# A change to a kernel

A Trainium2 kernel in Tile. Each change is traced through the code before it is run; then its result is given, and at the end why.

## The inputs

From the reference program:

~~~python
D_MODEL = 1024
BATCH = 1
SEQ = 256
DEPTH = 2
CTX_LEN = 256
GRID_W = 64
ROPE_DIM = 32
ROPE_BASE = 10000.0
DA_HEADS = 6
DA_QK = ROPE_DIM
DA_V = 2 * DA_QK
NA_HEADS = 6
NA_DIM = 64
NA_KH = 8
NA_KW = 16
MLA_HEADS = 4
MLA_Q_RANK = 256
MLA_KV_RANK = 128
MLA_NOPE = 64
MLA_ROPE = ROPE_DIM
MLA_V = 64
MIX_WIDTH = DA_HEADS * DA_V + NA_HEADS * NA_DIM + MLA_HEADS * MLA_V
SPLITS = (DA_HEADS * 2 * DA_QK, DA_HEADS * 2 * DA_QK, DA_HEADS * DA_V,
          NA_HEADS * NA_DIM, NA_HEADS * NA_DIM, NA_HEADS * NA_DIM,
          MLA_Q_RANK, MLA_KV_RANK, MLA_ROPE)
W_IN_COLS = sum(SPLITS)
SPLIT_POINTS = tuple(int(v) for v in np.cumsum(SPLITS)[:-1])
DA_SCALE = DA_QK ** -0.5
NA_SCALE = NA_DIM ** -0.5
MLA_SCALE = (MLA_NOPE + MLA_ROPE) ** -0.5
D_FF = 2816
CONV_W = 3
Q_BLOCK = 128
LN_EPS = 1e-6
NEG_INF = -1e30
DEEPNORM_ALPHA = (2 * DEPTH) ** 0.25
DEEPNORM_BETA = (8 * DEPTH) ** -0.25
kernel_name = "hybrid_diffmla_natten_convffn_dit"
~~~

The reference program's inputs, by name, type and shape:

~~~text
x: float32 [1, 256, 1024]
c: float32 [1, 1024]
ctx: float32 [1, 256, 1024]
c_ctx: float32 [1024]
w_ada: float32 [2, 1024, 6144]
b_ada: float32 [2, 6144]
w_in: float32 [2, 1024, 2720]
lam_q1: float32 [2, 32]
lam_k1: float32 [2, 32]
lam_q2: float32 [2, 32]
lam_k2: float32 [2, 32]
diff_norm_w: float32 [2, 64]
na_rpb: float32 [2, 6, 15, 31]
mla_q_norm_w: float32 [2, 256]
mla_kv_norm_w: float32 [2, 128]
w_uq: float32 [2, 256, 384]
w_ukv: float32 [2, 128, 512]
w_out: float32 [2, 1024, 1024]
ln1_g: float32 [2, 1024]
ln1_b: float32 [2, 1024]
w_up: float32 [2, 1024, 5632]
conv_w: float32 [2, 3, 5632]
conv_b: float32 [2, 5632]
w_down: float32 [2, 2816, 1024]
ln2_g: float32 [2, 1024]
ln2_b: float32 [2, 1024]
~~~

## The kernel

This version passes the check below. Parts that the changes do not touch are left out, as marked.

~~~python
import math
from contextlib import ExitStack
import numpy as np
import concourse.bass as bass
import concourse.tile as tile
from concourse import mybir
F32 = mybir.dt.float32
F32R = mybir.dt.float32r
AF = mybir.ActivationFunctionType
ALU = mybir.AluOpType
AX = mybir.AxisListType
PSUM = bass.MemoryType.PSUM
L = 2
D = 1024
KD = 8
SEQ = 256
GRID_W = 64
D_FF = 2816
NFF = 22
HA, HB, HC = 6, 6, 4
EPS = 1e-6
ALPHA = (2 * L) ** 0.25
A_SCALE = 32 ** -0.5
B_SCALE = 64 ** -0.5
C_SCALE = 96 ** -0.5
NEG = -1e30
CTX, LAT = slice(0, 256), slice(256, 512)
ROT = [16 * (i // 16) + (i % 16 + 8) % 16 for i in range(32)]
CORE = (("qf",), ("hl",), ("vm",), ("sq",), ("pT",), ("rpb",), ("p1",), ("rot",),
        ("cosk", "sink", "bones", "ones", "m01", "mneg"), ("st", "stq", "stk"), ("p0",), ("vt",))
ORDERS = ("v0 ck cq v1 mk aq0 mq ak1 bq2 C1 ak0 aq1 C0 aq2 A0 bk1 ak2 A1 bk2 bq1 A2 bk0 bq0 v2 B2 B0 W3 B1 W0 W1",
          "cq v0 ck v1 mq aq1 mk aq2 ak0 ak1 C0 aq0 C1 ak2 f A1 bq0 bk1 A0 bk0 bk2 bq1 A2 bq2 v2 B0 B1 W3 W1 B2 W0")
EARLY = (0, 4)
PF = 3
DP = (2, 1)
RX = 4
RING = 8
XB = (2, 2, 2, 3)
HMB = (2, 2, 3, 2)
PRE = ((0, 1),)
EF = (12, 13, 14)
NMOD = (1, 0, 5, 1, 5)
DEFER = ((2, 4), (1, 3))
class Slices:
    def __init__(self, ap, ring):
        self.ap, self.ring = ap, ring
    def raw(self, n):
        self.ring.append(self.ring.pop(0))
        return self.ring[-1]
    def tile(self, shape, dt, tag=None, name=None, bufs=1):
        o = {"ac0": 0, "ac1": 1024, "bada": 2048}[tag]
        return self.ap[:, o:o + shape[1]]
class Pools:
    def __init__(self, groups):
        self.groups = groups
    def tile(self, shape, dt, tag=None, name=None, bufs=1):
        key = tag or name
        for pl, keys in self.groups:
            if key in keys:
                return pl.tile(shape, dt, tag=key, name=name, bufs=bufs)
        raise KeyError(key)
def build(nc, tc, st, I, out):
    P = 128
    def pool(stack, name, side="left"):
        return stack.enter_context(tc.tile_pool(name=name, bufs=1, side=side, reuse_waits="tile"))
    const = pool(st, "const")
    sm = st.enter_context(tc.tile_pool(name="sm", bufs=8))
    wp = pool(st, "wp")
    tmp = pool(st, "tmp")
    h1 = pool(st, "h1")
    ps = st.enter_context(tc.tile_pool(name="ps", bufs=1, space=PSUM))
    dp = st.enter_context(tc.tile_pool(name="dp", bufs=1, space=bass.MemoryType.DRAM))
    V, S, G, T = nc.vector, nc.scalar, nc.gpsimd, nc.tensor
    def bank(tag, bufs):
        return ps.tile([P, 512], F32, tag=tag, name=tag, bufs=bufs)
    def acc():
        return bank("acc", 3)
    def adap():
        return bank("ada", 1)
    def scp():
        return bank("sc", 2)
    def tpp():
        return bank("tp", 2)
    def load(dst, src):
        nc.sync.dma_start(out=dst, in_=src)
    def wraw(n):
        return wp.tile([P, n], F32, tag="raw", name="raw", bufs=4)
    def wsplit(src, n, pl=None, tag="", bufs=3, ring=False):
        raw = pl.tile([P, n], F32, tag="raw" + tag, name="raw", bufs=1) if pl and bufs == 1 and not ring else wraw(n)
        load(raw, src)
        pl = pl or wp
        hi = pl.tile([P, n], F32R, tag="whi" + tag, name="whi", bufs=bufs)
        lo = pl.tile([P, n], F32R, tag="wlo" + tag, name="wlo", bufs=bufs)
        S.copy(hi, raw)
        V.tensor_tensor(lo, raw, hi.bitcast(F32), ALU.subtract)
        return hi, lo
    def split_from(src, hi, lo):
        S.copy(hi, src)
        V.tensor_tensor(lo, src, hi.bitcast(F32), ALU.subtract)
    def split_scaled(src, hi, lo, scale):
        S.mul(hi, src, scale)
        V.scalar_tensor_tensor(lo, src, scale, hi.bitcast(F32), ALU.mult, ALU.subtract)
    def mm3(o, lh, ll, rh, rl, first, last):
        T.matmul(o, lhsT=lh, rhs=rh, start=first, stop=False)
        T.matmul(o, lhsT=lh, rhs=rl, start=False, stop=False)
        return T.matmul(o, lhsT=ll, rhs=rh, start=False, stop=last).ins
    def f_mm(po, w, k0, ks, c, first, last):
        for k in ks:
            r = mm3(po[:, c], w[0][:, k - k0, :], w[1][:, k - k0, :], hT["hi"][:, k, c], hT["lo"][:, k, c],
                    first and k == ks[0], last and k == ks[-1])
        return r
    def v_mm(po, w, ks, pr, e, first, last):
        tok = slice(256 * pr + 128 * e, 256 * pr + 128 * e + 128)
        for k in ks:
            hi, lo = w[k // 4]
            r = mm3(po[:, 256 * e:256 * e + 256], hT["hi"][:, k, tok], hT["lo"][:, k, tok],
                    hi[:, k % 4, :], lo[:, k % 4, :], first and k == ks[0], last and k == ks[-1])
        return r
    def vk_cols(l, k0, n):
        return I["w_vk"][l, :, 288 * k0:288 * (k0 + n)]
    def kview(w, k):
        return [a.rearrange("p (k c) -> p k c", k=k) for a in w]
    LO, HI = list(range(4)), list(range(4, KD))
    early = {}
    cT = const.tile([P, KD, 2], F32, name="cT")
    load(cT, I["cT"])
    ident = const.tile([P, P], F32, name="ident")
    load(ident, I["ident"])
    scT = const.tile([P, KD, 32], F32, name="scT")
# ... lines 130 to 133 left out
    mhalf = const.tile([P, 1], F32, name="mhalf")
    V.memset(mhalf, -0.5)
    epsc = const.tile([P, 1], F32, name="epsc")
    V.memset(epsc, EPS)
    K = {}
    def load_consts():
        K["nrm"] = const.tile([P, L, 4], F32, name="nrm")
        load(K["nrm"], I["nrm"])
        K["lamv"] = const.tile([P, L, 4, 32], F32, name="lamv")
        load(K["lamv"].rearrange("p l a b -> p (l a b)"), I["lamv"].partition_broadcast(P))
    def load_tables(ap):
        for n, w in (("cosk", 256), ("sink", 256),
                     ("bones", 128), ("ones", 128), ("m01", 64), ("mneg", 64)):
            K[n] = ap.tile([P, w], F32, name=n)
            load(K[n], I[n])
    ROUNDS = {"e0": (0, 128), "e1": (256, 128), "e2": (512, 128), "e3": (768, 128), "a0": (0, 256), "a1": (512, 256), "b": (2048, 512), "c": (4096, 256), "d": (5120, 256)}
    adaT = {}
    garow = {}
    def ada_w(l, r, k, h, raw=wraw):
        c0 = ROUNDS[r][0]
        raw = raw(1024) if l or r == "d" else next_slot()
        src = I["w_ada"][l, k * P:(k + 1) * P]
        if r[0] == "a":
            src = src[:, 0:2048].rearrange("p (v s c) -> p s v c", v=2, s=2)[:, c0 // 512]
            load(raw.rearrange("p (v c) -> p v c", v=2), src)
        else:
            load(raw, src[:, c0 + 1024 * h:c0 + 1024 * h + 1024])
        return raw
    def ada_vec(l, r, ap, conds):
        w = ROUNDS[r][1]
        nh = w // 256
        po = None
        for h in range(nh):
            ac = [ap.tile([P, 1024], F32, tag=f"ac{c}", name="ac", bufs=1) for c in conds]
            for k in range(KD):
# ... lines 169 to 175 left out
                yield
            po = po or tpp()
            for c in conds:
                for g in range(4):
                    T.matmul(po[32 * g:32 * g + 32, 256 * h:256 * h + 256], lhsT=sel[c],
                             rhs=ac[c][:, 256 * g:256 * g + 256],
                             start=(c == conds[0] and h == 0), stop=(c == conds[-1] and h == nh - 1), tile_position=(0, 32 * g))
        ada_fin(l, r, po, ap, ("bada", "ac0", 1024))
    def ada(l, r):
        po = adap()
        nh = ROUNDS[r][1] // 256
        for k in range(KD):
            for h in range(nh):
                raw = ada_w(l, r, k, h)
                for g in range(4):
                    T.matmul(po[32 * g:32 * g + 32, 256 * h:256 * h + 256], lhsT=scT[:, k, :],
                             rhs=raw[:, 256 * g:256 * g + 256],
                             start=(k == 0 and h == 0), stop=(k == KD - 1 and h == nh - 1), tile_position=(0, 32 * g))
                yield
        ada_fin(l, r, po, tmp)
    def ada_fin(l, r, po, pl, tags=("bada", "adarow", 512), bt=None):
        w = ROUNDS[r][1]
        if bt is None:
            bt = pl.tile([P, 512], F32, tag=tags[0], name="bada", bufs=1)[:, 0:w]
            load(bt, I["b_ada_" + r][l])
        row = pl.tile([P, tags[2]], F32, tag=tags[1], name="adarow", bufs=1)[:, 0:w]
        V.tensor_tensor(row, po[:, 0:w], bt, ALU.add)
        ni = w // 128
        if r != "d":
            pt = tpp()
            for i in range(ni):
                T.transpose(pt[:, 128 * i:128 * i + 128], row[:, 128 * i:128 * i + 128], ident)
            at = const.tile([P, 2, 4, ni], F32, tag="adaT" + r, name="adaT" + r, bufs=2)
            V.tensor_copy(at, pt[:, 0:w].rearrange("p (i j w) -> p w j i", i=ni, j=4)[:, 0:2])
            if r[0] in "ae":
                V.tensor_scalar_add(at[:, :, 2:4, :], at[:, :, 2:4, :], 1.0)
# ... lines 212 to 214 left out
        if r in "bd":
            scr = dp.tile([2, D], F32, tag="scr" + r, name="scr", bufs=2)
# ... lines 217 to 220 left out
    def pump(n):
        while n and pend:
            try:
                next(pend[0])
                n -= 1
            except StopIteration:
                pend.pop(0)
    def flush():
        while pend:
            pump(1)
    def shift_scale(l, ffn, k, c):
        def col(r, j, i):
            return adaT[l, r][:, c, j, i:i + 1]
        if not ffn and l == 0:
            return col(f"e{k // 2}", k % 2, 0), col(f"e{k // 2}", 2 + k % 2, 0)
        if not ffn:
            r = f"a{k // 4}"
            return col(r, k % 4 // 2, k % 2), col(r, 2 + k % 4 // 2, k % 2)
        return col("b", k // 2, 2 + k % 2), col("c", k // 2, k % 2)
    def gate_row(l, r, cond, j, slot):
        t = tmp.tile([P, 512], F32, tag=("bada", "adarow")[slot], name="gate", bufs=1)
        load(t, garow[l, r][cond, 512 * j:512 * j + 512].partition_broadcast(P))
        return t
    def lnrow(pl, name, l):
        t = pl.tile([P, D], F32, tag=name, name=name, bufs=1)
        load(t, I[name][l].partition_broadcast(P))
        return t
    hT = {"last": silu_c}
    def half_stats(src, j, sb=None):
        sb = sb or sm.tile([P, 2, 6], F32, tag="bn", name="bn")
        V.bn_stats(sb[:, j, :], src[:, 512 * j:512 * j + 512])
        return sb
    def stats(src, sb=None):
        sb = half_stats(src, 1, sb or half_stats(src, 0))
        mv = sm.tile([P, 4], F32, tag="mv", name="mv")
        V.bn_aggr(mv[:, 0:2], sb)
        V.tensor_scalar_add(mv[:, 2:3], mv[:, 1:2], EPS)
        rs = sm.tile([P, 2], F32, tag="rs", name="rs")
        hT["pow"] = G.tensor_tensor(rs[:, 0:1], mv[:, 2:3], mhalf, ALU.pow).ins
        return mv, rs
    def centred(src, sums, pl, jt):
        junk = pl.tile([P, 512], F32, tag=jt, name="junk", bufs=1 + (jt == "xn")).bitcast(mybir.dt.bfloat16)
        mv = sm.tile([P, 4], F32, tag="mv", name="mv")
        hT["nm"] = V.tensor_scalar(mv[:, 0:1], sums[0], sums[1], -1.0 / D, ALU.add, ALU.mult).ins
        hT["ac"] = S.activation(junk, src, AF.Square, bias=mv[:, 0:1], accum_out=mv[:, 1:2]).ins
        V.tensor_scalar(mv[:, 2:3], mv[:, 1:2], 1.0 / D, EPS, ALU.mult, ALU.add)
        rs = sm.tile([P, 2], F32, tag="rs", name="rs")
        hT["pow"] = G.tensor_tensor(rs[:, 0:1], mv[:, 2:3], mhalf, ALU.pow).ins
        return mv, rs
    def shift(mv, rs):
        V.scalar_tensor_tensor(rs[:, 1:2], mv[:, 0:1], -1.0, rs[:, 0:1], ALU.mult, ALU.mult)
    def new_h():
        hT["hi"] = h1.tile([P, KD, 512], F32R, tag="hi", name="hhi")
        hT["lo"] = h1.tile([P, KD, 512], F32R, tag="lo", name="hlo")
    def modulated(lp, l, ffn, t, src, normed=False, gs=((0, 4), (4, 4)), sums=None):
        cond = 1 if t < 2 else 0
        if not normed:
            mv, rs = sums
            V.tensor_tensor(rs[:, 1:2], mv[:, 0:1], rs[:, 0:1], ALU.mult)
        for k0, n in gs:
            xs = src[:, 128 * k0:128 * (k0 + n)]
            if normed:
                xn = xs
            else:
                xn = lp.tile([P, 512], F32, tag="xn", name="xn", bufs=XB[l + 2 * ffn])
                G.tensor_scalar(xn, xs, rs[:, 0:1], rs[:, 1:2], ALU.mult, ALU.add)
            pt = tpp()
            for i in range(n):
                T.transpose(pt[:, 128 * i:128 * i + 128], xn[:, 128 * i:128 * i + 128], ident)
            h = lp.tile([P, 4, 128], F32, tag="hmod", name="hmod", bufs=2 if normed else HMB[l + 2 * ffn])[:, 0:n, :]
            nm = NMOD[0 if normed else 1 + l + 2 * ffn]
            if nm > 4:
                nm = 4 if (k0 == 4) == (nm == 5) else 0
            for i in range(n):
                sh, scl = shift_scale(l, ffn, k0 + i, cond)
                if i >= nm:
                    S.activation(h[:, i, :], pt[:, 128 * i:128 * i + 128], AF.Identity, scale=scl, bias=sh)
                else:
                    V.tensor_scalar(h[:, i, :], pt[:, 128 * i:128 * i + 128], scl, sh, ALU.mult, ALU.add)
            hi = hT["hi"][:, k0:k0 + n, 128 * t:128 * t + 128]
            lo = hT["lo"][:, k0:k0 + n, 128 * t:128 * t + 128]
            hT["mod"] = S.copy(hi, h).ins
            V.tensor_tensor(lo, h, hi.bitcast(F32), ALU.subtract)
    def proj(w, cols, m=P):
        hi, lo = (a.rearrange("p (k c) -> p k c", k=KD) for a in w)
        po = acc()
        for c in cols:
            for k in range(KD):
                mm3(po[:m, c], hi[:, k, :], lo[:, k, :], hT["hi"][:, k, c], hT["lo"][:, k, c],
                    k == 0, k == KD - 1)
        return po
    def rope(ap, dst, po, p0, p1, cos, sin):
        r = ap.tile([P, 256], F32, tag="rot", name="rot", bufs=2)
        V.stream_shuffle(r[p0:p1], po[p0:p1, LAT], ROT)
        V.tensor_tensor(r[p0:p1], r[p0:p1], sin[p0:p1], ALU.mult)
        V.tensor_tensor(dst, po[p0:p1, LAT], cos[p0:p1], ALU.mult)
        V.tensor_tensor(dst, dst, r[p0:p1], ALU.add)
    def softmax_rows(sc, nk, ap, tag):
        nm = sm.tile([P, 1], F32, tag="nm", name="nm")
        V.reduce_max(nm, sc[:, 0:nk], axis=AX.X, negate=True)
        p = ap.tile([P, 512], F32, tag=tag, name="p", bufs=2)
        sums = sm.tile([P, 2], F32, tag="sums", name="sums")
        hT["exp"] = S.activation(p[:, 0:nk], sc[:, 0:nk], AF.Exp, bias=nm, accum_out=sums[:, 0:1]).ins
        V.reciprocal(sums[:, 1:2], sums[:, 0:1])
        return p, sums
    def to_pT(ap, p, nk):
        pT = ap.tile([P, 4, 128], F32, tag="pT", name="pT", bufs=4)
        pt = tpp()
        for kc in range(nk // P):
            T.transpose(pt[:, 128 * kc:128 * kc + 128], p[:, 128 * kc:128 * kc + 128], ident)
        S.copy(pT[:, 0:nk // P, :], pt[:, 0:nk].rearrange("p (k q) -> p k q", q=P))
        return pT
    def pv(po, qt, pTs, vt, c0, nk):
        n = nk // P
        for kc in range(n):
            for e in range(2):
                T.matmul(po[64 * e:64 * e + 64, 128 * qt:128 * qt + 128],
                         lhsT=vt[:, kc, c0 + 64 * e:c0 + 64 * e + 64],
                         rhs=pTs[e][:, kc, :], start=(kc == 0), stop=(kc == n - 1), tile_position=(0, 64 * e))
    ALL = slice(0, 512)
    K["res"] = None
    xr = {}
    lst = ExitStack()
    lp = pool(lst, "la0", "right")
    xin = {}
    xn0 = {}
    def load_x(ts):
        for t in ts:
            x = lp.tile([P, D], F32, tag="xin", name="xin", bufs=4)
            src = I["ctx"] if t < 2 else I["x"]
            load(x, src[(t % 2) * P:(t % 2) * P + P, :])
            xin[t] = x
    def norm_x(ts):
        for t in ts:
            mv, rs = stats(xin[t])
            shift(mv, rs)
            S.activation(xin[t], xin[t], AF.Identity, scale=rs[:, 0:1], bias=rs[:, 1:2])
    def next_slot():
        return ring.tile([P, 1024], F32, tag="rawr", name="rawr", bufs=RING)
    def load_round(s):
        raws = [lp.tile([P, 1024], F32, tag="rawx", name="rawx", bufs=RX) if s == 2 else next_slot() for _ in range(4)]
        for kp, raw in enumerate(raws):
            load(raw, I["w_ada_e"][s, kp])
        return raws
    def load_early(s):
        raw = lp.tile([P, 1280], F32, tag="rawe", name="rawe", bufs=2)
        load(raw, I["w_e"][s])
        return raw
    def split_early(raw):
        hi = lp.tile([P, 1280], F32R, tag="ehi", name="ehi", bufs=2)
        lo = lp.tile([P, 1280], F32R, tag="elo", name="elo", bufs=2)
        split_from(raw, hi, lo)
        return kview((hi, lo), 2)
    def ada_round(s, raws):
        po = adap()
        for k in range(KD):
            for g in range(4):
                T.matmul(po[32 * g:32 * g + 32, 0:128], lhsT=scT[:, k, :],
                         rhs=raws[k // 2][:, 512 * (k % 2) + 128 * g:512 * (k % 2) + 128 * g + 128],
                         start=(k == 0), stop=(k == KD - 1), tile_position=(0, 32 * g))
        ada_fin(0, f"e{s}", po, tmp, bt=ebias[:, 128 * s:128 * s + 128])
    def h_chunk(k, groups):
        pt = tpp()
        h = lp.tile([P, 512], F32, tag="hmod", name="hmod", bufs=3)
        for pr in groups:
            for t in (2 * pr, 2 * pr + 1):
                T.transpose(pt[:, 128 * t:128 * t + 128], xin[t][:, 128 * k:128 * k + 128], ident)
        for pr in groups:
            c = slice(256 * pr, 256 * pr + 256)
            sh, scl = shift_scale(0, False, k, 1 - pr)
            S.activation(hT["hi"][:, k, c], pt[:, c], AF.Identity, scale=scl, bias=sh)
            V.tensor_scalar(h[:, c], pt[:, c], scl, sh, ALU.mult, ALU.add)
        c = slice(256 * min(groups), 256 * max(groups) + 256)
        V.tensor_tensor(hT["lo"][:, k, c], h[:, c], hT["hi"][:, k, c].bitcast(F32), ALU.subtract)
    def early_f(n, w, k, cols):
        c0 = 128 * n
        mm3(ef[n][:, cols], w[0][:, k % 2, c0:c0 + 128], w[1][:, k % 2, c0:c0 + 128],
            hT["hi"][:, k, cols], hT["lo"][:, k, cols], k == 0 and cols != CTX, k == KD - 1)
    def early_v(w, k, pr):
        for e in range(2):
            tok = slice(256 * pr + 128 * e, 256 * pr + 128 * e + 128)
            mm3(evb[pr][:, 256 * e:256 * e + 256], hT["hi"][:, k, tok], hT["lo"][:, k, tok],
                w[0][:, k % 2, 384:640], w[1][:, k % 2, 384:640], k == 0 and e == 0, k == KD - 1 and e == 1)
    new_h()
    ring_st = ExitStack()
    ring = pool(ring_st, "ring")
    load_x([2, 3])
    ebias = lp.tile([P, 512], F32, name="ebias")
# ... lines 409 to 417 left out
    for s in range(4):
# ... lines 419 to 429 left out
        if s < 3:
            wes.append(load_early(s + 1))
            raws, nxt = nxt, load_round(s + 2) if s < 2 else None
        if s == 3:
# ... lines 434 to 447 left out
        for k in ks:
            for n in range(len(EF)):
                early_f(n, w, k, ALL)
            if s < 3 and k == ks[0]:
                ada_round(s + 1, raws)
            for pr in (1, 0):
# ... lines 454 to 458 left out
    for l in range(L):
# ... lines 460 to 464 left out
        nq = 256 if last else 512
        q0c = 256 if last else 0
        toks = [2, 3] if last else [2, 3, 0, 1]
        conds = [0] if last else [0, 1]
# ... lines 469 to 473 left out
        pr = sm.tile([P, 2, 32], F32, tag="lampr", name="lampr", bufs=2)
        lam = sm.tile([P, 4], F32, tag="lam", name="lam")
# ... lines 476 to 482 left out
        nw = sm.tile([P, 4], F32, tag="nw", name="nw")
        V.tensor_scalar_mul(nw[:, 0:1], K["nrm"][:, l, 0:1], 1.0 - lam_init)
        V.tensor_scalar_mul(nw[:, 1:3], K["nrm"][:, l, 1:3], C_SCALE)
        core = ExitStack()
        ap = Pools([(pool(core, f"at{l}_{i}", "right"), keys) for i, keys in enumerate(CORE)])
        load_tables(ap)
        vt = ap.tile([P, 4, 800], F32, name="vt")
        vm = ap.tile([P, 4, 256], F32, name="vm")
        def proj_v(u):
            if u == 1:
                return proj_vk()
            c0 = 272 * u
            pos, w, ks, prs = early.pop("v", (None, {}, LO + HI, (1, 0)))
            for kb in sorted({k // 4 for k in ks}):
                w[kb] = w.get(kb) or kview(wsplit(I["w_v"][l, u, kb], 1024), 4)
            for pr in (1, 0):
                if not pos:
                    pump(PF)
                po = pos[pr] if pos else acc()
                for e in range(2):
                    if pr in prs:
                        v_mm(po, w, ks, pr, e, ks[0] == 0, e == 1 or ks[0] == 0)
                S.copy(vt[:, 2 * pr:2 * pr + 2, c0:c0 + 256], po.rearrange("p (t c) -> p t c", t=2))
        def vk_weights():
            vkw.update(early.pop("vk", None) or {k0: kview(wsplit(vk_cols(l, k0, 3), 864), 3) for k0 in (0, 3)})
            raw = wraw(576)
            load(raw, vk_cols(l, 6, 2))
            hi, lo = (st_k().rearrange("p a c -> p (a c)")[:, 0:576] for _ in range(2))
            split_from(raw, hi, lo)
            vkw[6] = kview((hi, lo), 2)
        vkw = {}
        def proj_vk():
            w = vkw
            for t in (2, 3, 0, 1):
                tok = slice(128 * t, 128 * t + 128)
                po = acc() if last and t % 2 else scp()
                for k in range(KD):
                    hi, lo = w[k // 3 * 3]
                    mm3(po[:, 0:288], hT["hi"][:, k, tok], hT["lo"][:, k, tok], hi[:, k % 3, :], lo[:, k % 3, :],
                        k == 0, k == KD - 1)
                pump(PF)
                S.copy(vt[:, t, 256:544], po[:, 0:288])
        def fm(i, cols):
            if i in early:
                po, w, rest = early.pop(i)
                k0 = 0 if w else 4
                w = w or kview(wsplit(I["w_f"][l, i, :, 512:1024], 512), 4)
                for c, ks in rest:
                    f_mm(po, w, k0, ks, c, False, c == CTX)
                return po
            w = wsplit(I["w_f"][l, i], 1024)
            pump(PF)
            return proj(w, [LAT, CTX] if cc["early"] and cols == ALL else [cols])
        def hl_tile(n):
            return ap.tile([P, 2, n], F32R, tag="hl", name="hl", bufs=1)
        def stage(hl, n, heads, order, name):
            p = P // heads
            d = dp.tile([heads, len(order), p, n], F32, tag=name, name=name, bufs=2)
            for s, w in enumerate(order):
                G.dma_start(d[:, s], hl[:, w, :].bitcast(F32))
            return d
        def score3(banks, q, k, rows, r0, qs, nk):
            for t, (a, b) in enumerate(((0, 0), (0, 1), (1, 0))):
                for n, sc in enumerate(banks):
                    r = slice(r0 + rows * n, r0 + rows * n + rows)
                    T.matmul(sc[:, 0:nk], lhsT=q[r, a, qs], rhs=k[r, b, 0:nk], start=t == 0, stop=t == 2,
                             tile_position=(r.start, 0))
        def st_q(dt=F32R):
            return ap.tile([P, 2, nq], dt, tag="stq" if last else "st", name="stq", bufs=7 if last else 9)
        def st_k(dt=F32R):
            return ap.tile([P, 2, 512], dt, tag="stk" if last else "st", name="stk", bufs=8 if last else 9)
        late = ([], [])
        def drain(n, lag):
            while len(late[n]) > lag:
                late[n].pop(0)()
        def heads(i, sco, vv, c0, fin):
            for name, q0, nk in streams:
                box = {}
                for qt in range(2):
                    qs = slice(q0 - q0c + 128 * qt, q0 - q0c + 128 * qt + 128)
                    pTs = []
                    def finish(qt=qt, pTs=pTs, box=box, nk=nk, q0=q0):
                        if qt == 0:
                            box["po"] = tpp()
                        pv(box["po"], qt, pTs, vv, c0 + 128 * i, nk)
                        if qt == 1:
                            fin(box["po"][:, 0:256], slice(q0 - q0c, q0 - q0c + 256))
                    for e in range(2):
                        p = sco(2 * i + e, e, qs, qt, nk, name)
                        def transposed(p=p, e=e, pTs=pTs, nk=nk, finish=finish):
                            pTs.append(to_pT(ap, p, nk))
                            if e == 1:
                                late[1].append(finish)
                        late[0].append(transposed)
                        drain(0, 1)
                        drain(1, 1)
        def simple_fin(k):
            def f(po, c):
                split_from(po, mix[0][:, k, c], mix[1][:, k, c])
            return f
        def normed(sc, nk):
            p, s = softmax_rows(sc, nk, ap, "p0")
            V.tensor_scalar_mul(p[:, 0:nk], p[:, 0:nk], s[:, 1:2])
            return p
        aqs, aks = {}, {}
        def proj_aq(i):
            po = fm(i, qc)
            q = ap.tile([P, 512], F32, tag="qf", name="qf", bufs=2)
            rope(ap, q[:, LAT], po, 0, P, K["cosk"], K["sink"])
            if not last:
                S.copy(q[:, CTX], po[:, CTX])
            hq = hl_tile(nq)
            split_scaled(q[:, qc], hq[:, 0, :], hq[:, 1, :], A_SCALE)
            dq = stage(hq, nq, 4, (0, 1, 0), "daq")
            for e in range(2):
                q = st_q()
                vq = dq[2 * e:2 * e + 2].rearrange("m s p t -> (s p) m t").bitcast(F32R)
                G.dma_start(q[0:96], vq)
                aqs[2 * i + e] = q
        def proj_ak(i):
            po = fm(3 + i, ALL)
            k = ap.tile([P, 512], F32, tag="qf", name="kf", bufs=2)
            rope(ap, k[:, LAT], po, 0, P, K["cosk"], K["sink"])
            S.copy(k[:, CTX], po[:, CTX])
            hk = hl_tile(512)
            split_from(k, hk[:, 0, :], hk[:, 1, :])
            dk = stage(hk, 512, 4, (0, 0, 1), "dak")
            for e in range(2):
                k = st_k()
                vk = dk[2 * e:2 * e + 2].rearrange("m s p t -> (s p) m t").bitcast(F32R)
                G.dma_start(k[0:96], vk)
                aks[2 * i + e] = k
        def attn_a(i):
            def sco(h, e, qs, qt, nk, name):
                pq = []
                for m in range(2):
                    sc = scp()
                    T.matmul(sc[:, 0:nk], lhsT=aqs[h][0:96, m, qs], rhs=aks[h][0:96, m, 0:nk], start=True, stop=True)
                    pq.append(softmax_rows(sc, nk, ap, f"p{m}"))
                (p0, s0), (p1, s1) = pq
                V.tensor_tensor(s1[:, 1:2], s1[:, 1:2], lam[:, 2:3], ALU.mult)
                V.tensor_scalar_mul(p1[:, 0:nk], p1[:, 0:nk], s1[:, 1:2])
                V.scalar_tensor_tensor(p0[:, 0:nk], p0[:, 0:nk], s0[:, 1:2], p1[:, 0:nk], ALU.mult, ALU.add)
                return p0
            def fin(po, c):
                sq = ap.tile([P, 256], F32, tag="sq", name="sq", bufs=2)
                S.activation(sq, po, AF.Square)
                pm = tpp()
                T.matmul(pm[:, 0:256], lhsT=K["bones"], rhs=sq, start=True, stop=True)
                S.activation(sq, pm[:, 0:256], AF.Ln, bias=epsc)
                S.activation(sq, sq, AF.Exp, scale=-0.5)
                V.scalar_tensor_tensor(sq, po, nw[:, 0:1], sq, ALU.mult, ALU.mult)
                split_from(sq, mix[0][:, i, c], mix[1][:, i, c])
            heads(i, sco, vt, 0, fin)
        bqs, bks = {}, {}
        def proj_bq(i):
            po = fm(6 + i, qc)
            bqs[i] = st_q()
            split_scaled(po[:, qc], bqs[i][:, 0, :], bqs[i][:, 1, :], B_SCALE)
        def proj_bk(i):
            po = fm(9 + i, ALL)
            bks[i] = st_k()
            split_from(po, bks[i][:, 0, :], bks[i][:, 1, :])
        def attn_b(i):
            banks = []
            def sco(h, e, qs, qt, nk, name):
                if e == 0:
                    banks[:] = [scp() for _ in range(2)]
                    score3(banks, bqs[i], bks[i], 64, 0, qs, nk)
                sc = banks[e]
                if name == "lat":
                    bt = ap.tile([P, 256], F32, tag="rpb", name="rpb", bufs=3)
                    load(bt, I["rpb"][l, h, qt])
                    b3 = bt.rearrange("p (a c) -> p a c", c=64)
                    with tc.issue_after(hT["pow"]):
                        G.tensor_tensor(b3, b3, K["m01"].unsqueeze(1).to_broadcast([P, 4, 64]), ALU.mult)
                    G.tensor_tensor(b3, b3, K["mneg"].unsqueeze(1).to_broadcast([P, 4, 64]), ALU.add)
                    V.tensor_tensor(sc[:, LAT], sc[:, LAT], bt, ALU.add)
                return normed(sc, nk)
            heads(i, sco, vt, 416 if i else 384, simple_fin(3 + i))
        def rms_fm(pos, n, c, wcol, dst):
            pm = tpp()
            sqs = []
            for po in pos:
                sq = ap.tile([P, 512], F32, tag="p0", name="csq", bufs=2)
                S.activation(sq[:, c], po[:, c], AF.Square)
                sqs.append(sq)
            for i, sq in enumerate(sqs):
                T.matmul(pm[:, c], lhsT=K["ones"], rhs=sq[:, c], start=(i == 0), stop=(i == len(sqs) - 1))
# ... lines 672 to 674 left out
            tq = ap.tile([P, 512], F32, tag="p1", name="tq", bufs=2)
# ... lines 676 to 679 left out
            for i, po in enumerate(pos):
                y = ap.tile([P, 512], F32, tag="p1", name="cy", bufs=2)
# ... lines 682 to 685 left out
        def proj_cq():
            cq = [st_q() for _ in range(2)]
            cc["q"] = cq
            rms_fm([fm(12, qc), fm(13, qc)], 256, qc, nw[:, 1:3],
                   [[cq[j][:, i, :] for i in range(2)] for j in range(2)])
        def proj_ck():
            cc["kv"] = st_k()
            rms_fm([fm(14, ALL)], 128, ALL, K["nrm"][:, l, 3:4], [[cc["kv"][:, j, :]] for j in range(2)])
        def proj_mk():
            ckv = cc["kv"]
            pkr = tpp()
            for t in range(4):
                T.transpose(pkr[0:96, 128 * t:128 * t + 128], vt[:, t, 448:544], ident)
            mk.extend([st_k(F32) for _ in range(2)])
            kr = mk[0][64:96, 0, :]
            rope(ap, kr[:, LAT], pkr, 64, 96, K["cosk"], K["sink"])
            S.copy(kr[:, CTX], pkr[64:96, CTX])
            for h in range(1, 4):
                G.tensor_copy(mk[h // 2][64:96, h % 2, :], kr)
            uh, ul = wsplit(I["w_ukv"][l], 512)
            for i in range(2):
                po = acc()
                c = slice(128 * i, 128 * i + 128)
                mm3(po, uh[:, c], ul[:, c], ckv[:, 0, :], ckv[:, 1, :], True, True)
                S.copy(mk[i][0:64, 0, :], po[0:64, :])
                S.copy(mk[i][0:64, 1, :], po[64:128, :])
            for t in range(4):
                po = acc()
                tok = slice(128 * t, 128 * t + 128)
                mm3(po[:, 0:256], ckv[:, 0, tok], ckv[:, 1, tok], uh[:, 256:512], ul[:, 256:512], True, True)
                S.copy(vm[:, t, :], po[:, 0:256])
        def proj_mq():
            cq = cc["q"]
            qh, ql = (a.rearrange("p (k c) -> p k c", k=2) for a in wsplit(I["w_uq"][l], 768))
            mq.extend([st_q(F32) for _ in range(2)])
            for i in range(3):
                po = acc()
                for k in range(2):
                    c = slice(128 * i, 128 * i + 128)
                    mm3(po[:, qc], qh[:, k, c], ql[:, k, c], cq[0][:, k, :], cq[1][:, k, :], k == 0, k == 1)
                if i < 2:
                    for e in range(2):
                        S.copy(mq[i][0:64, e, :], po[64 * e:64 * e + 64, qc])
            q = ap.tile([P, 512], F32, tag="qf", name="qr", bufs=2)
            rope(ap, q[:, LAT], po, 0, P, K["cosk"], K["sink"])
            if not last:
                S.copy(q[:, CTX], po[:, CTX])
            for h in range(4):
                S.copy(mq[h // 2][64:96, h % 2, :], q[32 * h:32 * h + 32, qc])
        def attn_c(i):
            def sco(h, e, qs, qt, nk, name):
                sc = scp()
                T.matmul(sc[:, 0:nk], lhsT=mq[i][0:96, e, qs], rhs=mk[i][0:96, e, 0:nk], start=True, stop=True)
                return normed(sc, nk)
            heads(i, sco, vm, 0, simple_fin(6 + i))
        if not last:
            pend.extend([ada(l, "b"), ada(l, "c")])
        outp = {}
        odone = []
        def out_mm(po, t, jb, w, kk, done):
            j = 2 * jb + kk
            tok = slice(128 * t - q0c, 128 * t - q0c + 128)
            c = slice(512 * kk, 512 * kk + 512)
            mm3(po, mix[0][:, j, tok], mix[1][:, j, tok], w[0][:, c], w[1][:, c],
                not done and kk == 0, len(done) == 3 and kk == 1)
        def out_early(jb):
            for hf in range(2 if last else 1):
                w = wsplit(I["w_out"][l, hf, jb], 1024)
                for t in toks:
                    if not odone:
                        outp[t, hf] = acc() if len(outp) < 3 else adap()
                for kk in range(2):
                    for t in toks:
                        out_mm(outp[t, hf], t, jb, w, kk, odone)
            odone.append(jb)
        parts = {"W": out_early, "cq": proj_cq, "ck": proj_ck, "mk": proj_mk, "mq": proj_mq, "v": proj_v, "aq": proj_aq,
                 "ak": proj_ak, "bq": proj_bq, "bk": proj_bk, "A": attn_a, "B": attn_b, "C": attn_c, "f": flush}
        seq = ORDERS[l].split()
        for n, part in enumerate(seq):
            if part[0] in "ABC" and not mix:
                flush()
                ring_st.close()
                h2 = pool(hst, f"h2{l}")
                mix.extend(h2.tile([P, KD, nq], F32R, tag=v, name="mix" + v) for v in ("hi", "lo"))
            cc["early"] = n < EARLY[l]
            if not n:
                vk_weights()
            parts[part.rstrip("0123")](*map(int, part[len(part.rstrip("0123")):]))
        with tc.issue_after(hT["exp"]):
            S.preload_act_table_set("silu_and_others")
        drain(0, 0)
        drain(1, 0)
        core.close()
        def resid(ts, name):
            rp = pool(rst if ts[0] < 2 else st, name, "right")
            for t in ts:
                xr[t] = rp.tile([P, D], F32, name=f"xr{t}")
                src = I["ctx"] if t < 2 else I["x"]
                load(xr[t], src[(t % 2) * P:(t % 2) * P + P, :])
        rst = ExitStack()
        if l == 0:
            resid([2, 3], "rlat")
            resid([0, 1], "rctx")
        rsum = {}
        def gated(gates, po, t, hf):
            c = slice(512 * hf, 512 * hf + 512)
            if hf == 0:
                rsum[t] = sm.tile([P, 4], F32, tag="rsum", name="rsum")
                V.memset(rsum[t][:, 3:4], 0.0)
            V.tensor_tensor(po, po, gates[1 if t < 2 else 0], ALU.mult)
            V.scalar_tensor_tensor(xr[t][:, c], xr[t][:, c], ALPHA, po, ALU.mult, ALU.add,
                                   accum_out=rsum[t][:, hf:hf + 1])
        pst = {}
        first_half = {}
        def out_norm(pl, g, b, t):
            mv, rs = stats(xr[t], first_half[t])
            y = pl.tile([P, D], F32, tag="pn", name="pn", bufs=2)
            halves = [slice(512 * hf, 512 * hf + 512) for hf in range(2)]
            for c in halves:
                V.scalar_tensor_tensor(y[:, c], xr[t][:, c], mv[:, 0:1], g[:, c], ALU.subtract, ALU.mult)
            for c in halves:
                V.scalar_tensor_tensor(xr[t][:, c], y[:, c], rs[:, 0:1], b[:, c], ALU.mult, ALU.add)
                load(out[128 * (t - 2):128 * (t - 2) + 128, c], xr[t][:, c])
        def jt(pl):
            return "junk" if pl is lf else "xn"
        def pre(pl, g, t):
            r = rsum[t]
            mv, rs = centred(xr[t], (r[:, 0:1], r[:, 1:2]), pl, jt(pl))
            pst[t] = mv, rs, pl, g
        def pre2(t):
            mv, rs, pl, g = pst[t]
            y = pl.tile([P, D], F32, tag="pn", name="pn", bufs=1 + last)
            V.scalar_tensor_tensor(y, xr[t], mv[:, 0:1], g, ALU.add, ALU.mult)
            pst[t] = y, rs
        def post(pl, b, t):
            r = rsum[t]
            y, rs = pst.pop(t)
            hT["dv"] = V.scalar_tensor_tensor(xr[t], y, rs[:, 0:1], b, ALU.mult, ALU.add, accum_out=r[:, 2:3]).ins
            pst[t] = centred(xr[t], (r[:, 2:3], r[:, 3:4]), pl, jt(pl))
        def token_major(pl, rnd, name, order, act, off, wpl, nres, head, tail, allres=False, nkeep=0):
            nb = len(order)
            def mm(po, t, jb, w, kk, first=None, fin=None):
                j = 2 * jb + kk
                first = jb == order[0] if first is None else first
                fin = jb == order[-1] if fin is None else fin
                tok = slice(128 * t - off, 128 * t - off + 128)
                c = slice(512 * kk, 512 * kk + 512)
                mm3(po, act(0, j)[:, tok], act(1, j)[:, tok], w[0][:, c], w[1][:, c],
                    first and kk == 0, fin and kk == 1)
            def blk(ws, hf, jb, n):
                if jb not in ws:
                    ws[jb] = wsplit(I[name][l, hf, jb], 1024, wpl, f"s{hf}", n)
                return ws[jb]
# ... lines 839 to 864 left out
            st_ord = [order[:nb - nres] for _ in passes]
            if nkeep and len(passes) > 1:
                st_ord[1] = st_ord[0][-nkeep:] + st_ord[0][:-nkeep]
            blocks = [(0, jb) for jb in rem] + [(1, jb) for jb in st_ord[0]]
# ... lines 869 to 871 left out
            def fetch(n):
                while blocks and len(ready) < n:
                    hf, jb = blocks.pop(0)
                    ready.append(wsplit(I[name][l, hf, jb], 1024))
            def take():
                fetch(1)
                w = ready.pop(0)
                return w
# ... lines 880 to 894 left out
            for n, ts in enumerate(passes):
                pos = {t: acc() for t in ts}
                for i, jb in enumerate(st_ord[n]):
                    w = kept.pop(jb, None) or take()
                    if n == 0 and len(passes) > 1 and jb in st_ord[1][:nkeep]:
                        kept[jb] = w
                    elif not kept:
                        fetch(1)
                    pump(DP[1])
                    for kk in range(2):
                        for t in ts:
                            mm(pos[t], t, jb, w, kk, i == 0, nres == 0 and i == nb - 1)
                for t in ts:
                    for jb in order[nb - nres:]:
                        w = blk(ws, 1, jb, nres)
                        for kk in range(2):
                            mm(pos[t], t, jb, w, kk, nres == nb and jb == order[0], jb == order[-1])
                    gated(gates, pos[t], t, 1)
                    head(t)
# ... lines 914 to 918 left out
        JB = 14
        nlat = 0 if last else 3
        off = 256 if last else 0
        conv = up.tile([P, 2 * NFF, 4], F32, name="conv")
        load(conv, I["conv"][l])
        gt = []
        def g_tiles(pl, n, name, shared=False):
            ts = [pl.tile([P, n, nq], F32R, tag=h if shared else name + h, name=name + h) for h in ("hi", "lo")]
            gt.extend([(ts[0][:, i, :], ts[1][:, i, :]) for i in range(n)])
        def gsl(v, j):
            return gt[j][v]
        def up_pair(j, c):
            n = c.stop - c.start
            co = slice(c.start - off, c.stop - off)
            u = []
            for v in range(2):
# ... lines 935 to 941 left out
                t = up.tile([P, nq], F32, tag=f"u{v}", name="u", bufs=2)[:, 0:n]
# ... lines 943 to 946 left out
                V.scalar_tensor_tensor(t3[:, :, 0:255], p3[:, :, 1:], cw[:, 2:3], t3[:, :, 0:255], ALU.mult, ALU.add)
                u.append(t)
                if v == 0 or j % 4 == 0:
                    pump(1)
# ... lines 951 to 963 left out
        def head1(t):
            pre(lf, g1, t)
            if not (last and t == 3):
                pre2(t)
        def tail1(ts):
# ... lines 969 to 974 left out
            for t in ts:
                if last and t == 3:
                    with tc.issue_after(hT["nm"]):
                        pre2(t)
                with tc.issue_after(nm):
                    post(lf, b1, t)
                if last and t == 2:
                    modulated(lf, l, True, t, xr[t], sums=pst.pop(t))
                if t == 3:
# ... lines 984 to 986 left out
            for t in ts:
                if t in pst:
                    modulated(lf, l, True, t, xr[t], sums=pst.pop(t))
            if last and PRE:
                hT["t3"] = hT["mod"],
            if mix_up:
                up_pair(2, LAT)
        token_major(pp, "b", "w_out", [3, 0, 1, 2], lambda v, j: mix[v][:, j, :], 256 if last else 0, wo, 4, head1, tail1,
                    allres=last)
        npre = 2 if last and PRE else 0
        if not npre:
            wo_st.close()
# ... lines 999 to 1008 left out
        if not last:
            av = pool(ust, "av", "right")
            pend.append(ada_vec(l, "d", av, (0, 1)))
            pend.extend([ada_vec(l + 1, "a0", av, (0, 1)), ada_vec(l + 1, "a1", av, (0, 1))])
        for j in range(nlat + npre, NFF):
# ... lines 1014 to 1018 left out
        if not last:
            free = [h1.tile([P, KD, 512], F32R, tag=n, name="ada" + n).bitcast(F32).rearrange("p k c -> p (k c)")
# ... lines 1021 to 1023 left out
        def head2(t):
            if last:
                out_norm(pq, g2, b2, t)
            else:
                pre(pq, g2, t)
                pre2(t)
# ... lines 1030 to 1056 left out
def _tables():
# ... lines 1058 to 1074 left out
    col = np.arange(GRID_W)
    c0 = np.clip(col - 8, 0, GRID_W - 16)
    band = (col[None, :] >= c0[:, None]) & (col[None, :] < c0[:, None] + 16)
    band = np.broadcast_to(band[None, :, :], (2, GRID_W, GRID_W)).reshape(128, GRID_W)
    c["m01"] = band.astype(f)
    c["mneg"] = np.where(band, 0.0, NEG).astype(f)
    return c
def _layout(I):
    f = np.float32
    A = _tables()
# ... lines 1085 to 1087 left out
    A["w_ada"] = I["w_ada"]
    for r, c0, n in (("b", 2048, 512), ("c", 4096, 256), ("d", 5120, 256)):
        b = np.zeros((L, 4, 32, n), f)
        b[:, :, 0:2, :] = I["b_ada"][:, c0:c0 + 4 * n].reshape(L, n // 256, 4, 1, 256).transpose(0, 2, 3, 1, 4).reshape(L, 4, 1, n)
        A["b_ada_" + r] = b.reshape(L, 128, n)
    A["w_ada_e"] = I["w_ada"][0, :, 0:2048].reshape(4, 2, 128, 2, 4, 256).transpose(4, 0, 2, 1, 3, 5).reshape(4, 4, 128, 1024)
    for s in range(4):
        b = np.zeros((L, 4, 32, 128), f)
        b[:, :, 0:2, :] = I["b_ada"][:, 0:2048].reshape(L, 2, 4, 2, 1, 128)[:, :, s].reshape(L, 4, 1, 128)
        A.setdefault("b_ada_e", []).append(b[0].reshape(128, 128))
    A["b_ada_e"] = np.concatenate(A["b_ada_e"], 1)
    for s in range(2):
# ... lines 1100 to 1132 left out
def kernel(**inputs):
    import concourse.bacc as bacc
    from concourse.bass_utils import run_bass_kernel_spmd
    arrays = _layout({k: np.asarray(v) for k, v in inputs.items()})
    nc = bacc.Bacc("TRN2", target_bir_lowering=False, num_devices=1)
    I = {n: nc.dram_tensor(f"in_{n}", a.shape, F32, kind="ExternalInput").ap() for n, a in arrays.items()}
    o = nc.dram_tensor("out_0", (SEQ, D), F32, kind="ExternalOutput").ap()
    with tile.TileContext(nc) as tc:
        with ExitStack() as st:
            build(nc, tc, st, I, o)
    r = run_bass_kernel_spmd(nc, [{f"in_{n}": a for n, a in arrays.items()}], core_ids=[0])
    return r.results[0]["out_0"].reshape(1, SEQ, D)
~~~

## The check

Each version is built for the chip and then run in the instruction-level simulator with its race detector on. The run must end, and the outputs must be finite and agree with the reference within bounds. A version can fail by a data race, a semaphore race, a deadlock, NaN or inf, wrong values, a read of memory that it has not written, or a refusal by the build. The simulator fills memory that was never written with NaN and refuses most reads of bytes that still belong to an earlier tile. Tile gives a tile its slot at its first write; tiles of one tag take their slots in the order in which the code first writes them, while other ready work may be reordered; a deadlock over slots is found when the kernel is built. The race detector takes semaphore waits and drains, with what follows from them, as order. Queue order serves between TensorE's matmuls and transposes, except in the row-tile case below; on another engine it does not order a compute instruction's write after an earlier compute instruction's read, whatever the distance. It also counts as data races, when nothing orders them, two engines on one PSUM bank and 32-partition quadrant, reads included; two matmuls from different row tiles of one tiling mode into one bank and quadrant; and two Pool instructions in which different Q7 cores both read or both write the same 16 partitions, the cores being counted from each operand's start partition. A wait on an engine's compute instruction covers its earlier compute instructions. Most reads of SBUF or PSUM bytes last written under another tensor's name are refused, padding included.

## Change 1, to the kernel above

~~~diff
--- before.py
+++ after.py
@@ -323,18 +323,16 @@
         hT["exp"] = S.activation(p[:, 0:nk], sc[:, 0:nk], AF.Exp, bias=nm, accum_out=sums[:, 0:1]).ins
         V.reciprocal(sums[:, 1:2], sums[:, 0:1])
         return p, sums
-    def to_pT(ap, p, nk):
-        pT = ap.tile([P, 4, 128], F32, tag="pT", name="pT", bufs=4)
+    def to_pT(p, nk, pT, qt):
         pt = tpp()
         for kc in range(nk // P):
             T.transpose(pt[:, 128 * kc:128 * kc + 128], p[:, 128 * kc:128 * kc + 128], ident)
-        S.copy(pT[:, 0:nk // P, :], pt[:, 0:nk].rearrange("p (k q) -> p k q", q=P))
-        return pT
-    def pv(po, qt, pTs, vt, c0, nk):
+        S.copy(pT[:, 0:nk // P, 128 * qt:128 * qt + 128], pt[:, 0:nk].rearrange("p (k q) -> p k q", q=P))
+    def pv(po, pTs, vt, c0, nk):
         n = nk // P
         for kc in range(n):
             for e in range(2):
-                T.matmul(po[64 * e:64 * e + 64, 128 * qt:128 * qt + 128],
+                T.matmul(po[64 * e:64 * e + 64, 0:256],
                          lhsT=vt[:, kc, c0 + 64 * e:c0 + 64 * e + 64],
                          rhs=pTs[e][:, kc, :], start=(kc == 0), stop=(kc == n - 1), tile_position=(0, 64 * e))
     ALL = slice(0, 512)
@@ -557,21 +555,18 @@
                 late[n].pop(0)()
         def heads(i, sco, vv, c0, fin):
             for name, q0, nk in streams:
-                box = {}
+                pTs = [ap.tile([P, 4, 256], F32, tag="pT", name="pT", bufs=3) for _ in range(2)]
+                def finish(pTs=pTs, nk=nk, q0=q0):
+                    po = tpp()
+                    pv(po, pTs, vv, c0 + 128 * i, nk)
+                    fin(po[:, 0:256], slice(q0 - q0c, q0 - q0c + 256))
                 for qt in range(2):
                     qs = slice(q0 - q0c + 128 * qt, q0 - q0c + 128 * qt + 128)
-                    pTs = []
-                    def finish(qt=qt, pTs=pTs, box=box, nk=nk, q0=q0):
-                        if qt == 0:
-                            box["po"] = tpp()
-                        pv(box["po"], qt, pTs, vv, c0 + 128 * i, nk)
-                        if qt == 1:
-                            fin(box["po"][:, 0:256], slice(q0 - q0c, q0 - q0c + 256))
                     for e in range(2):
                         p = sco(2 * i + e, e, qs, qt, nk, name)
-                        def transposed(p=p, e=e, pTs=pTs, nk=nk, finish=finish):
-                            pTs.append(to_pT(ap, p, nk))
-                            if e == 1:
+                        def transposed(p=p, e=e, qt=qt, pTs=pTs, nk=nk, finish=finish):
+                            to_pT(p, nk, pTs[e], qt)
+                            if e == 1 and qt == 1:
                                 late[1].append(finish)
                         late[0].append(transposed)
                         drain(0, 1)
@@ -749,6 +744,7 @@
             mm3(po, mix[0][:, j, tok], mix[1][:, j, tok], w[0][:, c], w[1][:, c],
                 not done and kk == 0, len(done) == 3 and kk == 1)
         def out_early(jb):
+            drain(1, 0)
             for hf in range(2 if last else 1):
                 w = wsplit(I["w_out"][l, hf, jb], 1024)
                 for t in toks:
~~~

### Trace

1. The diff, hunk by hunk.
- `to_pT` no longer allocates the `pT` tile. It copies one transposed block set into columns `128*qt:128*qt+128` of a given `pT`. It uses tags "tp" (PSUM, 2 slots) and "pT".
- `pv` drops `qt` and writes `po[64e:64e+64, 0:256]` with `rhs=pTs[e][:, kc, :]`, now 256 columns wide.
- `heads` makes two `pT` tiles of `[P, 4, 256]` per stream with `bufs=3`. `finish` runs once per stream and takes its own `tpp()`. `transposed` queues `finish` only at e == 1 and qt == 1.
- `out_early` gains `drain(1, 0)` at its head.

2. Shapes and operands. A `pT` tile is 4·256·4 = 4096 bytes per partition. Three take 12288 bytes, where four of 2048 took 8192. That is 4096 more in the "pT" pool, and the right-side total cannot be formed because lines are left out. The copy's destination `pT[:, 0:nk // P, 128*qt:...]` has nk/128 runs of 128, matching the source `p (k q) -> p k q`. The matmul has moving operand [128, 256], stationary [128, 64] and output [64, 256] in fp32, which is 1 KiB, inside one bank. These are F32 SBUF operands and a PSUM output, as TensorE needs.

3. Accumulation flags in `pv`. Is a start clearing a live group? For e = 0 the output is partitions 0-63, and for e = 1 partitions 64-127. The Trainium skill's PSUM page says a first matmul clears bits over the bank and the quadrants it writes. The two groups lie in different quadrants, so kc = 0 of e = 1 leaves e = 0 alone. Both halves of the 256 columns now belong to one group, and the values come out the same.

4. Are both halves of `pTs[e]` written before `pv` reads them? The queue `late[0]` is first-in first-out. `finish` is appended by transposed(qt1, e1), after the other three of that stream. All of `pTs[e][:, 0:n, 0:256]` is therefore written in code order first, and the read goes only over kc < n. No unwritten bytes are reached.

5. When is `finish` emitted? Take attention C in layer 0, where `ORDERS[0]` has "C1 ak0 aq1 C0". Call two successive streams s and s+1, either within one `heads` call or across two. Let t(s,qt,e) be a `transposed` call.
- After the last head of s: `late[0]` = [t(s,1,1)], since `drain(0, 1)` leaves one.
- Head 0 of s+1: append t(s+1,0,0), pop t(s,1,1), which appends F(s) to `late[1]`. `drain(1, 1)` sees one entry if no older one remains, and does nothing. If an older F(s-1) remains, that one is popped.
- Head 1: append t(s+1,0,1), pop t(s+1,0,0). `late[1]` = [F(s)], not popped.
- Head 2: pop t(s+1,0,1). F(s) is not popped.
- Head 3: pop t(s+1,1,0). F(s) is not popped.
- Head 0 of s+2: pop t(s+1,1,1), which appends F(s+1). Now `late[1]` has two, and `drain(1, 1)` pops F(s).
So F(s) comes in the code after all four transposes of s+1.

6. Slots of "pT" for s = 0, the first stream of C1. t(0,0,0) gives pTs(0)[0] slot 0, and t(0,0,1) gives pTs(0)[1] slot 1. t(1,0,0) gives pTs(1)[0] slot 2. t(1,0,1) holds the first write of pTs(1)[1], the fourth tile over three slots. It needs pTs(0)[0] released. The last reader of that tile is `rhs=pTs[e][:, kc, :]` in F(0), which lies later in the code. Can F(0) run ahead of the blocked copy?

7. F(0) is on TensorE and its pT inputs are complete, so reordering could save it, since other ready work may move. Its output is `po = tpp()`, a tile of tag "tp" with `bank("tp", 2)`, and tiles of a tag are first written in code order. The "tp" tiles before it, in order:
- X, `pt` of t(1,0,1). The transposes fill it, and its copy goes to pTs(1)[1], which has no slot. X is held.
- Y, `pt` of t(1,1,0). Its copy goes to pTs(1)[0] in slot 2 and can run. Y is released.
- Z, `pt` of t(1,1,1). It takes Y's slot. Its copy also goes to pTs(1)[1], which has no slot. Z is held.
- po of F(0). It needs X or Z to be released.
X and Z both wait on pTs(1)[1]. That tile waits on pTs(0), which waits on the matmuls of F(0), which wait on po. The cycle is closed. Other "tp" users between, such as `ada_fin` transposes or `rope` inputs in `proj_mk`, only join the line.

8. Does anything empty `late[1]` earlier? The added `drain(1, 0)` sits in `out_early`, reached by part "W". In layer 0 the first W is "W3", after C1, C0, A0, A1, A2, B2 and B0. The `drain` calls after the part loop come later still. `flush` only runs `pend`. None falls between streams 0 and 1 of the attention, even if `streams`, whose line is left out, held just one entry: C1 and C0 would then be the two successive streams.

9. Was the former order free of this? Before, `finish` ran for each qt, so F(s,qt) was followed within one pair by the next. Four slots held two pairs, and F(s,qt0) came after both transposes of the next pair, with no fifth tile first written before it. Now the two live streams need 2 + 2 = 4 slots, and there are 3.

10. The remaining place, `drain(1, 0)` in `out_early`. Layer 1 has "B0 B1 W3 W1 B2 W0". W1 reads mix blocks 2 and 3, and block 3 is written by F of B0. With the single finish per stream, that F would sit in `late[1]` until B2. The drain at W3 emits it, so the mix data are written in code order before W1 reads. In layer 0, W1's block 3 comes from B0, whose F is also emitted before by the drain at W0. The order of data is sound here.

11. Weighing. The space growth of 4 KiB is open, because the pool totals are not printed, and a refusal for space is the lesser possibility. Values, flags and coverage hold. The slot cycle of steps 6 and 7 needs no particular schedule: 3 slots of "pT", 2 of "tp" and code-order first writes force it at the second attention stream of layer 0. The forecast is that the build finds a deadlock over slots.

Verdict before the run: it deadlocks (chance of passing: 4 in 100).

### Result

The version deadlocked.

~~~text
DeadlockException: Deadlock detected!
Tile rsum_8974 (needed by I-8975, InstMemset from kernel.py::790) is waiting for a slot of tag 'rsum' (without tag= or offset=, a tile's tag is its name) of pool 'sm' (bufs=8); all of that tag's slots are held by rsum_3400, rsum_3404, rsum_3408, rsum_3412, rsum_6180, rsum_6184, rsum_6188, rsum_6192.
Tile rpb_2767 (needed by I-2768, InstDMACopy from kernel.py::85) is waiting for a slot of tag 'rpb' (without tag= or offset=, a tile's tag is its name) of pool 'at0_5' (bufs=3); all of that tag's slots are held by rpb_2689, rpb_2723, rpb_2749.
Tile gate_3416 (needed by I-3417, InstDMACopy from kernel.py::85) is waiting for a slot of tag 'bada' of pool 'tmp' (bufs=1); all of that tag's slots are held by gate_3366.
Tile gate_3418 (needed by I-3419, InstDMACopy from kernel.py::85) is waiting for a slot of tag 'adarow' of pool 'tmp' (bufs=1); all of that tag's slots are held by gate_3368.
Tile pT_1342 (needed by I-1383, InstTensorCopy from kernel.py::330) is waiting for a slot of tag 'pT' (without tag= or offset=, a tile's tag is its name) of pool 'at0_4' (bufs=3); all of that tag's slots are held by pT_1285, pT_1286, pT_1341.
Tile tp_1510 (needed by I-1511, InstMatmult from kernel.py::335) is waiting for a slot of tag 'tp' (without tag= or offset=, a tile's tag is its name) of pool 'ps' (bufs=2); all of that tag's slots are held by tp_1380, tp_1506.
Tile sc_1568 (needed by I-1569, InstMatmult from kernel.py::733) is waiting for a slot of tag 'sc' (without tag= or offset=, a tile's tag is its name) of pool 'ps' (bufs=2); all of that tag's slots are held by sc_1536, sc_1551.
Tile p_1540 (needed by I-1542, InstActivation from kernel.py::323) is waiting for a slot of tag 'p0' of pool 'at0_10' (bufs=2); all of that tag's slots are held by p_1501, p_1525.
[cut]
~~~

## Trying a fix

Steps 5 to 7 found this: `pT_1342`, wanted by the copy at line 330, faces `pT_1285`, `pT_1286` and `pT_1341`, while `tp_1510`, the output at line 335, faces `tp_1380` and `tp_1506`. `finish` can precede the fourth tile's first write; draining earlier needs no fourth slot.

~~~diff
--- before.py
+++ after.py
@@ -571,5 +571,5 @@
                         late[0].append(transposed)
                         drain(0, 1)
-                        drain(1, 1)
+                        drain(1, 1 - e)
         def simple_fin(k):
             def f(po, c):
~~~

At head 1 of the next stream, `drain(1, 0)` now emits the older `finish` after t(s+1,0,0) and before t(s+1,0,1). At most three `pT` tiles are then live, and both earlier "tp" copies have slots, so `po` gets one. `mix` is still written before each W part reads it. The new order adds no bytes. The open risk is the 12288-byte "pT" pool, a total over left-out lines, or a fault the deadlock hid. Chance of passing: 88 in 100.

The patched version passed the check.

The run confirms that the fourth tile finds a slot and that the three `pT` tiles of 4096 bytes fit. The patched version was not run on a chip. The patch cures the fault and keeps the one wide `finish` per stream. It gives up deferring `finish` past the last three transposes of the next stream. The added `drain(1, 0)` in `out_early` now finds `late[1]` empty, since each `heads` call ends at e == 1.

## Why change 1 failed

The deciding rule stands with the check: tiles of one tag are first written in code order. The output of a late `finish` therefore cannot pass the transpose outputs ahead of it, even when its inputs are ready.

Before the change, `bufs=4` covered it. The `finish` of one pair followed the transposes of the next pair only, so two pairs were live for four slots. The rpb, sc, p0, gate and rsum waits are likely knock-on.

On a chip. The build stops while the instructions are being ordered, so no program exists and nothing reaches a chip.

The trace in hindsight. The trace's forecast was right, and steps 5 to 7 decided it. Step 7 has a false aside: "Other "tp" users between, such as ... `rope` inputs in `proj_mk`". In `ORDERS[0]`, mk stands before C1, so it falls between no two attention streams there. The same aside names `ada_fin` transposes, but `flush()` empties `pend` before C1 and no printed line refills it during the attention parts. The cycle needs neither.

Step 8 covered the left-out `streams` line for both cases. Step 10's "that F would sit in `late[1]` until B2" rests on layer 1 having one stream, which is on a left-out line. Its statement that in layer 0 the drain at W0 emits B0's F holds only with one stream there. With two, the drain at W3 emits the F of B0's first stream, and `drain(1, 1)` within B1 emits the F of its second. Either way both stand before W1.

The 4096 extra bytes, left open in steps 2 and 11, are settled by the patched version: it keeps `bufs=3` at the wider shape and passed.

To carry over. When tiles are widened so that one deferred consumer serves several producers, recount how many are live when that consumer is emitted, and compare with `bufs`. Then check whether the consumer's own output tile queues behind the blocked producers' tiles of the same tag.
